# A change to a kernel

A Trainium2 kernel in raw Bass. Each change is traced through the code before it is run; then its result is given, and at the end why.

## The inputs

From the reference program:

~~~python
D_MODEL = 1024
BATCH = 1
SEQ = 256
DEPTH = 2
HEAD_DIM = 64
RMS_EPS = 1e-6
A_WIDTH = D_MODEL // 2
A_HEADS = A_WIDTH // HEAD_DIM
DECAY_LORA = 64
AAA_LORA = 64
GATE_LORA = 128
GN_EPS = 64e-5
B_WIDTH = D_MODEL // 2
B_GROUPS = 4
B_GROUP_DIM = B_WIDTH // B_GROUPS
CHUNK = 128
LN_EPS = 1e-5
OFF_K = A_WIDTH
OFF_V = 2 * A_WIDTH
OFF_W = 3 * A_WIDTH
OFF_A = OFF_W + DECAY_LORA
OFF_G = OFF_A + AAA_LORA
A_COLS = OFF_G + GATE_LORA
IN_COLS = A_COLS + 2 * B_WIDTH
Q_HEADS = D_MODEL // HEAD_DIM
KV_HEADS = 4
Q_PER_KV = Q_HEADS // KV_HEADS
WINDOW = 128
ROPE_THETA = 10000.0
QKV_COLS = (Q_HEADS + 2 * KV_HEADS) * HEAD_DIM
D_FF = 2816
N_EVEN = (DEPTH + 1) // 2
N_ODD = DEPTH // 2
kernel_name = "hybrid_rwkv7_gmlp_swa_macaron"
~~~

The reference program's inputs, by name, type and shape:

~~~text
x: float32 [1, 256, 1024]
positions: int32 [1, 256]
ffn1_norm: float32 [2, 1024]
ffn1_w_gate: float32 [2, 1024, 2816]
ffn1_w_up: float32 [2, 1024, 2816]
ffn1_w_down: float32 [2, 2816, 1024]
mix_norm: float32 [2, 1024]
ffn2_norm: float32 [2, 1024]
ffn2_w_gate: float32 [2, 1024, 2816]
ffn2_w_up: float32 [2, 1024, 2816]
ffn2_w_down: float32 [2, 2816, 1024]
ab_w_in: float32 [1, 1024, 2816]
ab_mu_shift: float32 [1, 1792]
rwkv_w0: float32 [1, 512]
rwkv_w_decay_up: float32 [1, 64, 512]
rwkv_a0: float32 [1, 512]
rwkv_w_aaa_up: float32 [1, 64, 512]
rwkv_w_gate_up: float32 [1, 128, 512]
rwkv_k_k: float32 [1, 512]
rwkv_k_a: float32 [1, 512]
rwkv_r_k: float32 [1, 8, 64]
rwkv_gn_gain: float32 [1, 512]
rwkv_gn_bias: float32 [1, 512]
sg_ln_gain: float32 [1, 512]
sg_ln_bias: float32 [1, 512]
sg_w_spatial: float32 [1, 4, 128, 128]
sg_b_spatial: float32 [1, 4, 128]
ab_w_out: float32 [1, 1024, 1024]
attn_w_qkv: float32 [1, 1024, 1536]
attn_b_qkv: float32 [1, 1536]
attn_q_norm: float32 [1, 64]
attn_k_norm: float32 [1, 64]
attn_sinks: float32 [1, 16]
attn_w_o: float32 [1, 1024, 1024]
attn_b_o: float32 [1, 1024]
~~~

## The kernel

This version passes the check below. Parts that the changes do not touch are left out, as marked.

~~~python
from contextlib import ExitStack
import concourse.bass as bass
from concourse import mybir
F32 = mybir.dt.float32
F32R = mybir.dt.float32r
I32 = mybir.dt.int32
ALU = mybir.AluOpType
ACT = mybir.ActivationFunctionType
AX = mybir.AxisListType.X
P = 128
D = 1024
T = 256
KD = D // P
# ... lines 14 to 16 left out
HD = 64
AH = 8
AW = 512
CT = AW // P
# ... lines 21 to 24 left out
QH = 16
# ... lines 26 to 48 left out
def build(nc, xT, gu_w, down_w, w_in, w_out, w_qkv, w_o, params, consts, positions, w_lora, w_gate,
          w_spatialT, b_spatial, out):
    with ExitStack() as ctx:
# ... lines 52 to 56 left out
        def S(name):
            if name not in sems:
                sems[name] = ctx.enter_context(nc.semaphore(name))
            return sems[name]
# ... lines 61 to 71 left out
        eps = sb("eps", [P, 4])
# ... lines 73 to 76 left out
        def at(name, off, shape, dt=F32):
            n = 4
            for s in shape[1:]:
                n *= s
            assert off % 32 == 0 and off + n <= room - 64, (name, off, n, room)
            return nc.alloc_sbuf_tensor_at(name, shape, dt, offset=base + off)
        KB = 1024
        TEMP = 0
        FREE = 8 * KB
        HOFF = FREE + (room - 64 - 8 * KB - 16 * KB - 44 * KB) // 32 * 32
        AHI = HOFF + 16 * KB
        ALO = AHI + 22 * KB
# ... lines 89 to 97 left out
        lin = [ps(f"lin{i}") for i in range(4)]
        mix = [ps(f"mix{i}") for i in range(4)]
        banks = mix + lin
        def pc(name, j=0, n=1, rows=slice(0, P)):
            return par[rows, PCOLS[name][0] + j:PCOLS[name][0] + j + n]
        def cc(name):
            a, n = CCOLS[name]
            return con[:, a:a + n]
        ident = cc("ident")
# ... lines 107 to 142 left out
        ETs = at("ETs", AHI + 14 * KB, [P, 3, CT, CH])
        Fs = at("Fs", ALO, [P, 3, CT, CH])
        ysum = at("ysum", HOFF, [P, CT, T])
        ysq = at("ysq", HOFF + 4 * KB, [P, CT, T])
        yst = at("yst", HOFF + 8 * KB, [P, 2, T])
        qz = at("qz", FREE, [P, 12, T])
        cosT = at("cosT", FREE + 12 * KB, [P, T])
# ... lines 150 to 165 stand in the diff
            full = (n1 - n0) // 4
            if full >= 2:
                with eng.Fori(0, full) as i:
# ... lines 169 to 176 left out
        GAIN_AFTER = {1: "mix_norm0", 3: "ffn2_norm0", 5: "ffn1_norm1", 7: "mix_norm1", 9: "ffn2_norm1"}
        NORM_NO = {-1: 1, 1: 2, 3: 3, 5: 4, 7: 5, 9: 6}
        HBASE = {-1: 0, 1: 8, 3: 16, 5: 24, 7: 32, 9: 40}
        def steps_to(n):
            return 4 + FIRST[n]
# ... lines 182 to 184 left out
        def _(sp):
            sp.dma_start(x[:, :, :], xT).then_inc(S("x_loaded"), 16)
            sp.dma_start(par[:, :], params).then_inc(S("params_loaded"), 16)
            srcs = {"gu": gu_w, "down": down_w, "w_in": w_in, "w_out": w_out, "qkv": w_qkv, "w_o": w_o}
            for n, (name, steps, tiles, inst) in enumerate(LINEARS):
                g0, src = FIRST[n], srcs[name]
                off = inst * steps if name in ("gu", "down") else 0
                def load(j, q, i):
                    slot = (g0 + q) % 4
                    if n > 0 or q >= 4:
                        sp.wait_ge(S("lo_done"), 2 * (g0 + j - 4) + 2)
# ... lines 196 to 198 left out
                if n == 0:
                    for j in range(4):
                        load(j, j, 0)
                    sp.dma_start(con[:, :], consts).then_inc(S("consts_loaded"), 16)
                    rounds(sp, 4, steps, load)
                else:
                    rounds(sp, 0, steps, load)
                if name == "w_in":
                    sp.wait_ge(S("evacuated"), steps_to(2))
                    sp.dma_start(wsT[:, :, :], w_spatialT).then_inc(S("spatial_loaded"), 16)
# ... lines 209 to 216 stand in the diff
            sp.wait_ge(S("stored"), 16)
        @block.scalar
        def _(act):
            link_at = [0]
            def link(ins):
                link_at[0] += 1
                ins.then_inc(S("act_link"), 1)
                act.wait_ge(S("act_link"), link_at[0])
            def split_hi(n, j, q, i=0):
# ... lines 226 to 228 left out
                for s in range(2):
# ... lines 230 to 233 left out
                    nc.scalar.activation(w_hi[:, (2 * (g0 + q) + s) % 4, 0:tiles * P],
                                         raw[:, slot, s * tiles * P:(s + 1) * tiles * P],
                                         ACT.Copy).then_inc(S("hi_done"), 1)
            def silu(n, j, q):
                m = KF * LINEARS[n][3] + j
                act.wait_ge(S("evacuated"), steps_to(n) + j + 1)
                act.wait_ge(S("act_made"), m + 1)
                nc.scalar.activation(sil[:, q % 2, :], pre[:, q % 2, 0, :], ACT.Silu).then_inc(S("silu_done"), 1)
            def new_h(n, k):
                m = HBASE[n] + k
                nc.scalar.activation(h_hi[:, k, :], x[:, k, :], ACT.Copy,
                                     scale=pc(GAIN_AFTER.get(n, "ffn1_norm0"), k)).then_inc(S("h_hi_done"), 1)
                if m >= 2:
                    act.wait_ge(S("sq_added"), m - 1)
                nc.scalar.activation(sq[:, k % 2, :], x[:, k, :], ACT.Square).then_inc(S("sq_done"), 1)
            def norm_root(no):
# ... lines 250 to 252 left out
                nc.scalar.activation(root[:, :], mix[0][:, 0:T], ACT.Sqrt, scale=1.0 / D,
                                     bias=eps[:, 0:1]).then_inc(S("root_done"), 1)
            def late(n, j, q):
# ... lines 256 to 258 left out
                elif n in GAIN_AFTER:
                    act.wait_ge(S("evacuated"), steps_to(n) + j + 1)
                    for k in ((j,) if name == "down" else (2 * j, 2 * j + 1)):
                        new_h(n, k)
                elif name == "w_in" and j == 3:
                    act.wait_ge(S("evacuated"), steps_to(n) + 4)
                    nc.scalar.activation(zz[:, 18:22, 1:T + 1], zz[:, 18:22, 1:T + 1], ACT.Gelu).then_inc(S("s_gelu"), 1)
                    nc.scalar.activation(zz[:, 14:18, 1:T + 1], zz[:, 14:18, 1:T + 1], ACT.Gelu).then_inc(S("u_gelu"), 1)
                elif name == "w_in" and j == 6:
                    act.wait_ge(S("s_centred"), 1)
                    nc.scalar.activation(gt[:, :, :], zz[:, 18:22, 1:T + 1], ACT.Square).then_inc(S("s_squared"), 1)
                elif name == "w_in" and j == 10:
                    act.wait_ge(S("s_var"), 1)
                    nc.scalar.activation(g_rstd[:, :], mix[1][:, T:2 * T], ACT.Sqrt, scale=1.0 / AW,
                                         bias=eps[:, 1:2]).then_inc(S("s_root"), 1)
                elif name == "qkv":
                    act.wait_ge(S("evacuated"), steps_to(n) + j + 1)
# ... lines 276 to 281 stand in the diff
                    nc.scalar.activation(zz[:, 18 + f, 1:T + 1], zz[:, 18 + f, 1:T + 1], ACT.Identity,
                                         scale=pc("ln_gain", f), bias=pc("ln_bias", f)).then_inc(S("s_normed"), 1)
                act.wait_ge(S("mixed"), ZA)
                nc.scalar.activation(th[0:64, :], zs[0:64, 12, :], ACT.Tanh).then_inc(S("tanh_done"), 1)
                for c in range(CT):
                    nc.scalar.activation(kq[:, c, :], zs[:, 4 + c, :], ACT.Copy, scale=pc("k_k", c)
                                         ).then_inc(S("kq_made"), 1)
                act.wait_ge(S("kq_made"), CT)
                nc.scalar.activation(cs[:, :, :], kq[:, :, :], ACT.Square).then_inc(S("kq_squared"), 1)
                nc.scalar.activation(sgx[:, :], zs[:, 13, :], ACT.Sigmoid).then_inc(S("gate_in"), 1)
                act.wait_ge(S("decay_up"), 1)
                for c in range(CT):
                    nc.scalar.activation(sd[:, c, :], lin[c // 2][:, (c % 2) * T:(c % 2 + 1) * T], ACT.Sigmoid,
                                         bias=pc("w0", c)).then_inc(S("sd_made"), 1)
                act.wait_ge(S("iclr_up"), 1)
                for c in range(CT):
                    nc.scalar.activation(ic[:, c, :], lin[2 + c // 2][:, (c % 2) * T:(c % 2 + 1) * T], ACT.Sigmoid,
                                         bias=pc("a0", c)).then_inc(S("ic_made"), 1)
# ... lines 300 to 302 left out
                for c in range(CT):
                    nc.scalar.activation(BT[:, c, :], ic[:, c, :], ACT.Identity, scale=pc("k_a", c),
                                         bias=kfb[:, c:c + 1]).then_inc(S("kf_made"), 1)
                act.wait_ge(S("kk_sums"), 1)
                nc.scalar.activation(root[:, :], mix[0][:, 0:T], ACT.Sqrt).then_inc(S("kk_root"), 1)
                act.wait_ge(S("cs_made"), 1)
                nc.scalar.activation(ep[:, :, :], cs[:, :, :], ACT.Exp, scale=-KAPPA).then_inc(S("ep_made"), 1)
                act.wait_ge(S("csm_made"), 1)
                nc.scalar.activation(sd[:, :, :], sd[:, :, :], ACT.Exp, scale=-KAPPA).then_inc(S("pprev_made"), 1)
                nc.scalar.activation(cs[:, :, :], cs[:, :, :], ACT.Exp, scale=KAPPA).then_inc(S("en_made"), 1)
                ev = [0]
                def copy(dst, src, wait, value, done):
                    act.wait_ge(S(wait), value)
                    ev[0] += 1
                    nc.scalar.activation(dst, src, ACT.Copy).then_inc(S(done), 1)
# ... lines 318 to 337 left out
                nc.scalar.activation(ysq[:, :, :], Yc[:, :, :], ACT.Square).then_inc(S("y_squared"), 1)
                act.wait_ge(S("y_var"), 1)
                nc.scalar.activation(yst[:, 0, :], mix[0][:, 0:T], ACT.Sqrt, scale=1.0 / HD,
                                     bias=eps[:, 2:3]).then_inc(S("y_root"), 1)
                act.wait_ge(S("y_scaled"), 2)
                for c in range(CT):
                    nc.scalar.activation(Yc[:, c, :], Yc[:, c, :], ACT.Identity, scale=pc("gn_gain", c),
                                         bias=pc("gn_bias", c)).then_inc(S("y_normed"), 1)
                for c in range(2):
                    act.wait_ge(S("y_gated"), c + 1)
# ... lines 348 to 383 stand in the diff
                    if it >= 2:
                        act.wait_ge(S("pv"), it - 1)
                    src = lin[b][:, :].rearrange("p (h k q) -> p h k q", h=2, k=2)
                    nc.scalar.activation(pT[:, b, :, 0:n + 1, :], src[:, :, 0:n + 1, :], ACT.Copy
                                         ).then_inc(S("pT_made"), 1)
                def heads(it):
                    n, c, b = it // 8, it % 8, it % 2
                    act.wait_ge(S("pv"), it + 1)
                    nc.scalar.activation(y_hi[:, c, n * P:(n + 1) * P], lin[2 + b][:, 0:P], ACT.Copy
                                         ).then_inc(S("o_hi_done"), 1)
                exps(0)
                for it in range(16):
                    if it + 1 < 16:
                        exps(it + 1)
# ... lines 398 to 403 stand in the diff
            for k in range(KD):
                new_h(-1, k)
            act.wait_ge(S("setup"), 1)
            for n, (name, steps, tiles, inst) in enumerate(LINEARS):
# ... lines 408 to 414 left out
                    norm_root(NORM_NO[n - 1])
                if name == "gu":
                    def step(j, q, i):
# ... lines 418 to 423 stand in the diff
                        late(n, j - 2, j - 2)
                if name in ("w_in", "qkv"):
                    for j in range(2):
                        late(n, steps - 2 + j, steps - 2 + j)
                    for j in range(2):
                        split_hi(n + 1, j, j)
                    (rwkv_gmlp if name == "w_in" else attention)()
        @block.vector
        def _(dve):
            link_at = [0]
            def link(ins):
                link_at[0] += 1
                ins.then_inc(S("dve_link"), 1)
                dve.wait_ge(S("dve_link"), link_at[0])
# ... lines 438 to 449 left out
            def scale_gu(n, j, q):
# ... lines 451 to 453 left out
                nc.vector.tensor_tensor(pre[:, q % 2, :, :], bank(n, q)[:, :].rearrange("p (a t) -> p a t", a=2),
                                        rB[:, :].unsqueeze(1).to_broadcast([P, 2, T]), ALU.mult
                                        ).then_inc(S("evacuated"), 1)
# ... lines 457 to 462 left out
            def late(n, j, q):
# ... lines 464 to 468 left out
                if name == "down":
                    nc.vector.scalar_tensor_tensor(out=x[:, j, :], in0=src[:, 0:T], scalar=0.5, in1=x[:, j, :],
                                                   op0=ALU.mult, op1=ALU.add).then_inc(S("evacuated"), 1)
                    if n in GAIN_AFTER:
                        new_h_lo(n, j)
                elif name in ("w_out", "w_o"):
                    if name == "w_o" and j == 0:
                        dve.wait_ge(S("b_o_added"), KD)
                    nc.vector.tensor_tensor(x[:, 2 * j:2 * j + 2, :], src[:, :].rearrange("p (a t) -> p a t", a=2),
                                            x[:, 2 * j:2 * j + 2, :], ALU.add).then_inc(S("evacuated"), 1)
                    new_h_lo(n, 2 * j)
                    new_h_lo(n, 2 * j + 1)
                else:
                    if name == "w_in":
                        f = 14 + 2 * j if j < 4 else 2 * (j - 4)
                        dst = zz[:, f:f + 2, 1:T + 1]
                    else:
                        dst = qz[:, 2 * j:2 * j + 2, :]
                    nc.vector.tensor_tensor(dst, src[:, :].rearrange("p (a t) -> p a t", a=2),
                                            rB[:, :].unsqueeze(1).to_broadcast([P, 2, T]), ALU.mult
                                            ).then_inc(S("evacuated"), 1)
# ... lines 490 to 506 left out
            def norm_factor(no):
                dve.wait_ge(S("root_done"), no)
                nc.vector.reciprocal(rB[:, :], root[:, :]).then_inc(S("norm_ready"), 1)
                dve.wait_ge(S("norm_ready"), no)
            def rwkv_gmlp():
# ... lines 512 to 518 left out
                nc.vector.tensor_tensor(wsT[:, :, :], wsT[:, :, :], cc("causal").unsqueeze(1).to_broadcast([P, 4, P]),
                                        ALU.mult).then_inc(S("ws_masked"), 1)
# ... lines 521 to 546 left out
                nc.vector.reciprocal(rB[:, :], root[:, :]).then_inc(S("kk_inv"), 1)
# ... lines 548 to 568 left out
                nc.vector.tensor_tensor(KT[:, :, :], zs[:, 4:8, :], cs[:, :, :], ALU.mult).then_inc(S("K_made"), 1)
                link(nc.vector.tensor_tensor(ic[:, :, :], ic[:, :, :], cs[:, :, :], ALU.mult))
                nc.vector.scalar_tensor_tensor(out=BT[:, :, :], in0=kq[:, :, :], scalar=-1.0, in1=ic[:, :, :],
                                               op0=ALU.mult, op1=ALU.mult).then_inc(S("B_made"), 1)
# ... lines 573 to 578 left out
                for m in range(2):
                    for half in range(2):
# ... lines 581 to 596 left out
                        for r, b in enumerate((mix[3], lin[2], mix[0])):
                            dve.wait_ge(S("z_t"), 5 * u4 + r + 1)
                            nc.vector.tensor_tensor(Zt[:, :, :], v3(b), Zt[:, :, :], ALU.add).then_inc(S("Z_made"), 1)
                            dve.wait_ge(S("Z_made"), 5 * u4 + r + 1)
                        for r, (bx, bz) in enumerate(((mix[2], mix[3]), (lin[1], lin[2]))):
# ... lines 602 to 604 left out
                            nc.vector.tensor_tensor(Zt[:, :, :], v3(bz), Zt[:, :, :], ALU.add).then_inc(S("Z_made"), 1)
                            dve.wait_ge(S("Z_made"), 5 * u4 + 4 + r)
                        dve.wait_ge(S("q_t"), u4 + 1)
                        nc.vector.tensor_tensor(AR[:, cs2, m, 1, :], mix[1][:, 0:2 * P].rearrange("p (c t) -> p c t", c=2),
                                                AR[:, cs2, m, 1, :], ALU.add).then_inc(S("Q_made"), 1)
                        for c2 in range(2):
# ... lines 611 to 614 left out
                            for u in range(4):
                                po, c = 64 * (u % 2), 2 * half + u // 2
                                nc.vector.tensor_tensor(
                                    ETs[po:po + 64, n, c, :], (mix[3], lin[0])[c2][po:po + 64, (u // 2) * CH:(u // 2 + 1) * CH],
                                    ident[po:po + 64, po:po + 64], ALU.add).then_inc(S("E_made"), 1)
# ... lines 620 to 650 left out
                nc.vector.reciprocal(yst[:, 1, :], yst[:, 0, :]).then_inc(S("y_inv"), 1)
                for c in range(2):
                    dve.wait_ge(S("y_spread"), c + 1)
                    nc.vector.tensor_tensor(Yc[:, 2 * c:2 * c + 2, :],
                                            lin[2 + c][:, :].rearrange("p (a t) -> p a t", a=2),
                                            Yc[:, 2 * c:2 * c + 2, :], ALU.mult).then_inc(S("y_scaled"), 1)
                dve.wait_ge(S("y_normed"), CT)
                link(nc.vector.tensor_tensor(Yc[:, :, :], Yc[:, :, :], bonus[:, :, :], ALU.add))
                for c in range(2):
                    dve.wait_ge(S("gate_up"), c + 1)
                    nc.vector.tensor_tensor(Yc[:, 2 * c:2 * c + 2, :],
                                            mix[1 + c][:, :].rearrange("p (a t) -> p a t", a=2),
                                            Yc[:, 2 * c:2 * c + 2, :], ALU.mult).then_inc(S("y_gated"), 1)
                for c in range(2):
                    dve.wait_ge(S("y_hi_done"), c + 1)
# ... lines 666 to 672 stand in the diff
                PI = 3.14159274101257
                dve.wait_ge(S("pos_loaded"), 16)
                link(nc.vector.tensor_copy(posf[:, :], posi[:, :]))
                link(nc.vector.tensor_scalar(posf[:, :], posf[:, :], pc("inv_freq"), None, ALU.mult))
                turns = posi[:, :].bitcast(F32)
                for dst, quarter in ((sinT, 0.0), (cosT, 0.25)):
                    link(nc.vector.tensor_scalar(turns, posf[:, :], 1.0 / 6.283185307179586, quarter, ALU.mult, ALU.add))
                    link(nc.vector.tensor_scalar(turns, turns, ROUND, -ROUND, ALU.add, ALU.add))
                    link(nc.vector.scalar_tensor_tensor(out=dst[:, :], in0=turns, scalar=-C1, in1=posf[:, :],
                                                        op0=ALU.mult, op1=ALU.add))
                    link(nc.vector.scalar_tensor_tensor(out=dst[:, :], in0=turns, scalar=-C2, in1=dst[:, :],
                                                        op0=ALU.mult, op1=ALU.add))
                    link(nc.vector.scalar_tensor_tensor(out=dst[:, :], in0=turns, scalar=-C3, in1=dst[:, :],
                                                        op0=ALU.mult, op1=ALU.add))
                    if quarter:
                        link(nc.vector.tensor_scalar(dst[:, :], dst[:, :], PI / 2, None, ALU.add))
# ... lines 689 to 741 stand in the diff
                    dve.wait_ge(S("o_hi_done"), it + 1)
                    nc.vector.tensor_tensor(y_lo[:, c, n * P:(n + 1) * P], lin[2 + b][:, 0:P],
# ... lines 744 to 752 stand in the diff
                heads_lo(14)
                heads_lo(15)
            for i, e in enumerate((RMS_EPS, LN_EPS, GN_EPS, 0.0)):
                nc.vector.memset(eps[:, i:i + 1], e).then_inc(S("setup_parts"), 1)
            nc.vector.memset(ones[:, :], 1.0).then_inc(S("setup"), 1)
            nc.vector.memset(root[:, :], 1.0).then_inc(S("evacuated"), 4)
# ... lines 759 to 762 left out
            for n, (name, steps, tiles, inst) in enumerate(LINEARS):
# ... lines 764 to 770 left out
                    norm_factor(NORM_NO[n - 1])
                if name == "gu":
                    def step(j, q, i):
# ... lines 774 to 783 stand in the diff
                    for j in range(2):
                        split_lo(n + 1, j, j)
                    (rwkv_gmlp if name == "w_in" else attention)()
# ... lines 787 to 789 left out
        def _(pool):
# ... lines 791 to 831 left out
            for n, (name, steps, tiles, inst) in enumerate(LINEARS):
# ... lines 833 to 837 left out
                elif name == "w_in":
                    pool.wait_ge(S("zz_zeroed"), 1)
                    for j in range(4, 11):
                        pool.wait_ge(S("evacuated"), steps_to(n) + j + 1)
# ... lines 842 to 846 left out
        def _(pe):
            mm = nc.tensor.matmul
# ... lines 849 to 859 left out
            def step(n, j, q, i=0):
                name, _, tiles, inst = LINEARS[n]
                g0 = FIRST[n]
                b = lin[(g0 + q) % 4]
                pe.wait_ge(S("evacuated"), g0 + j + 1)
                for s in range(2):
                    pe.wait_ge(S("lo_done"), 2 * (g0 + j) + s + 1)
                    sub = (2 * (g0 + q) + s) % 4
                    if name == "down":
                        ready = (lambda k: pe.wait_ge(S("a_ready"), KF * inst + k + 1)) if q == 0 else None
                        products(b[:, 0:T], sub, 0, tiles, a_hi, a_lo, s * tiles, s == 1, s == 0, ready)
                    elif name in ("w_out", "w_o"):
                        products(b[:, s * T:(s + 1) * T], sub, 0, tiles, y_hi, y_lo, 0, True, True, None)
                    else:
                        ready = (lambda k: pe.wait_ge(S("h_ready"), HBASE[n - 1] + k + 1)) if q == 0 and s == 0 else None
                        products(b[:, s * T:(s + 1) * T], sub, 0, tiles, h_hi, h_lo, 0, True, True, ready)
            def stats(no):
                pe.wait_ge(S("sq_added"), 8 * no)
                pe.wait_ge(S("setup"), 1)
                mm(mix[0][:, 0:T], ones[:, :], ssq[:, 0, :], start=True, stop=True).then_inc(S("stats_done"), 1)
# ... lines 880 to 890 left out
            def rwkv_gmlp():
                pe.wait_ge(S("consts_loaded"), 16)
                pe.wait_ge(S("evacuated"), steps_to(3))
# ... lines 894 to 1060 left out
                for c in range(CT):
                    ins = mm(mix[0][32 * c:32 * c + 32, 0:T], cc("pick"), ysq[:, c, :], start=True, stop=True)
                ins.then_inc(S("y_var"), 1)
                pe.wait_ge(S("y_inv"), 1)
                for c in range(2):
                    for a in range(2):
                        ins = mm(lin[2 + c][:, a * T:(a + 1) * T], cc("spread")[:, (2 * c + a) * P:(2 * c + a + 1) * P],
                                 yst[:, 1, :], start=True, stop=True)
# ... lines 1069 to 1123 stand in the diff
                    pe.wait_ge(S("pT_made"), it + 1)
                    if it >= 2:
                        pe.wait_ge(S("o_lo_done"), it - 1)
                    for p in range(2):
                        kv = 2 * (c // 4) + p
                        for k in range(n + 1):
                            ins = mm(lin[2 + b][64 * p:64 * p + 64, 0:P], v_tok[:, k, kv * HD:(kv + 1) * HD],
# ... lines 1131 to 1139 stand in the diff
                values(15)
                pe.wait_ge(S("o_lo_done"), 16)
            pe.wait_ge(S("setup"), 1)
            for n, (name, steps, tiles, inst) in enumerate(LINEARS):
                step(n, 0, 0)
                if n - 1 in NORM_NO:
                    stats(NORM_NO[n - 1])
                step(n, 1, 1)
                if name == "w_in":
                    for j in range(2, steps):
                        step(n, j, j)
                        during_w_in(j)
# ... lines 1152 to 1161 stand in the diff
    return AR[:, :, :, which, :]
def constants():
    import numpy as np
    c = np.zeros((P, NCON), np.float32)
    def put(name, a):
        c[:, CCOLS[name][0]:CCOLS[name][0] + CCOLS[name][1]] = a
    i, j = np.arange(P)[:, None], np.arange(P)[None, :]
    put("ident", i == j)
    put("head_ones", i // HD == j // HD)
    swap = np.zeros((P, P))
# ... lines 1172 to 1186 left out
    pick = np.zeros((P, 32))
# ... lines 1188 to 1190 left out
    spread = np.zeros((P, CT, P))
# ... lines 1192 to 1196 left out
def kernel(x, positions, ffn1_norm, ffn1_w_gate, ffn1_w_up, ffn1_w_down, mix_norm,
# ... lines 1198 to 1217 left out
    for wg, wu in ((ffn1_w_gate[0], ffn1_w_up[0]), (ffn2_w_gate[0], ffn2_w_up[0]),
                   (ffn1_w_gate[1], ffn1_w_up[1]), (ffn2_w_gate[1], ffn2_w_up[1])):
        g, u = tiles(wg, P), tiles(wu, P)
        gu.append(np.stack([g, u], 2).reshape(KF, P, 2 * KD * P))
    down = [tiles(w, P).reshape(KD, P, KF * P)
            for w in (ffn1_w_down[0], ffn2_w_down[0], ffn1_w_down[1], ffn2_w_down[1])]
    w_in = A(ab_w_in[0])
# ... lines 1225 to 1231 stand in the diff
    for layer in range(2):
        put(f"ffn1_norm{layer}", feature(ffn1_norm[layer]))
        put(f"mix_norm{layer}", feature(mix_norm[layer]))
        put(f"ffn2_norm{layer}", feature(ffn2_norm[layer]))
    for name, v in (("mu", ab_mu_shift), ("w0", rwkv_w0), ("a0", rwkv_a0), ("k_k", rwkv_k_k), ("k_a", rwkv_k_a),
                    ("r_k", rwkv_r_k), ("gn_gain", rwkv_gn_gain), ("gn_bias", rwkv_gn_bias), ("ln_gain", sg_ln_gain),
                    ("ln_bias", sg_ln_bias), ("b_o", attn_b_o)):
        put(name, feature(A(v)[0]))
    put("b_qkv", feature(A(attn_b_qkv)[0][qcols]))
    put("q_norm", np.tile(A(attn_q_norm)[0], 2)[:, None])
    put("k_norm", np.tile(A(attn_k_norm)[0], 2)[:, None])
# ... lines 1243 to 1262 left out
    args, ins = {}, {}
# ... lines 1264 to 1272 left out
~~~

## The check

Each version is built for the chip and then run in the instruction-level simulator with its race detector on. The run must end, and the outputs must be finite and agree with the reference within bounds. A version can fail by a data race, a semaphore race, a deadlock, NaN or inf, wrong values, a read of memory that it has not written, or a refusal by the build. The simulator fills memory that was never written with NaN and refuses most reads of bytes that still belong to an earlier tile.

## Change 1, to the kernel above

~~~diff
--- before.py
+++ after.py
@@ -150,16 +150,17 @@
         sinT = at("sinT", FREE + 13 * KB, [P, T])
         posf = at("posf", FREE + 14 * KB, [P, T])
         posi = at("posi", FREE + 15 * KB, [P, T], I32)
+        swap = at("swap", FREE + 16 * KB, [P, 2, P])
+        sm = at("sm", FREE + 17 * KB, [P, 8, 16])
+        rq = at("rq", FREE + 17 * KB + 512, [P, 2, QH])
+        trot = at("trot", FREE + 18 * KB, [P, 2, 2, T])
+        v_tok = at("v_tok", FREE + 22 * KB, [P, 2, T])
+        rk = at("rk", FREE + 24 * KB, [P, 2, T])
         qr = at("qr", AHI, [P, 10, T])
-        qsq = at("qsq", HOFF, [P, 10, T])
-        v_tok = at("v_tok", AHI + 10 * KB, [P, 2, T])
-        rq = at("rq", AHI + 12 * KB, [P, 2, QH])
-        rk = at("rk", AHI + 13 * KB, [P, 2, T])
-        trot = at("trot", ALO + 8 * KB, [P, 2, T])
-        sc = at("sc", ALO + 10 * KB, [P, 2, 2, T])
-        pT = at("pT", ALO + 14 * KB, [P, 2, 2, 2, P])
-        sm = at("sm", ALO + 18 * KB, [P, 16, 16])
-        att = at("att", TEMP, [P, 2, T])
+        qsq = at("qsq", ALO + 8 * KB, [P, 10, T])
+        NSC = 4
+        sc = at("sc", HOFF, [P, NSC, 2, T])
+        pT = at("pT", HOFF + 8 * KB, [P, 2, 2, 2, P])
         YSB = [(lin[0], lin[1]), (lin[2], lin[3]), (mix[0], mix[1])]
         block = ctx.enter_context(nc.Block())
         def rounds(eng, n0, n1, body):
@@ -209,8 +210,7 @@
                     sp.dma_start(bsp[:, :, :], b_spatial).then_inc(S("spatial_loaded"), 16)
                     sp.dma_start(lora[:, :], w_lora).then_inc(S("lora_loaded"), 16)
                     sp.dma_start(wgate[:, :], w_gate).then_inc(S("lora_loaded"), 16)
-                if name == "qkv":
-                    sp.wait_ge(S("evacuated"), steps_to(8))
+                if n == 6:
                     sp.dma_start(posi[:, :], positions).then_inc(S("pos_loaded"), 16)
             sp.wait_ge(S("evacuated"), steps_to(11) + LINEARS[11][1])
             sp.dma_start(out, x[:, :, :]).then_inc(S("stored"), 16)
@@ -276,6 +276,10 @@
                     for f in (2 * j, 2 * j + 1):
                         nc.scalar.activation(qz[:, f, :], qz[:, f, :], ACT.Identity,
                                              bias=pc("b_qkv", f)).then_inc(S("qkv_biased"), 1)
+                    if j != 1:
+                        act.wait_ge(S("qkv_biased"), 2 * j + 2)
+                        nc.scalar.activation(qsq[:, max(2 * j - 2, 0):max(2 * j - 2, 0) + 2, :], qz[:, 2 * j:2 * j + 2, :],
+                                             ACT.Square).then_inc(S("q_squared"), 1)
             def rwkv_gmlp():
                 act.wait_ge(S("s_scaled"), 1)
                 for f in range(4):
@@ -348,36 +352,21 @@
                     nc.scalar.activation(y_hi[:, 2 * c:2 * c + 2, :], Yc[:, 2 * c:2 * c + 2, :], ACT.Copy
                                          ).then_inc(S("y_hi_done"), 1)
             def attention():
-                act.wait_ge(S("angles"), 1)
-                nc.scalar.activation(sinT[:, :], sinT[:, :], ACT.Sin).then_inc(S("rope_tables"), 1)
-                nc.scalar.activation(cosT[:, :], cosT[:, :], ACT.Sin).then_inc(S("rope_tables"), 1)
-                act.wait_ge(S("qkv_biased"), 12)
-                nc.scalar.activation(qsq[:, :, :], qz[:, 0:10, :], ACT.Square).then_inc(S("q_squared"), 1)
-                act.wait_ge(S("q_squared"), 1)
-                for f in range(10):
-                    nc.scalar.activation(qz[:, f, :], qz[:, f, :], ACT.Copy,
-                                         scale=pc("q_norm" if f < 8 else "k_norm")).then_inc(S("q_gained"), 1)
                 act.wait_ge(S("q_sums"), 2)
+                nc.scalar.activation(rk[0:64, 0, :], mix[0][0:64, T:2 * T], ACT.Sqrt, scale=1.0 / HD,
+                                     bias=eps[0:64, 0:1]).then_inc(S("rk_root"), 1)
                 nc.scalar.activation(rq[:, :, :], mix[0][:, 0:2 * QH].rearrange("p (m h) -> p m h", m=2), ACT.Sqrt,
                                      scale=1.0 / HD, bias=eps[:, 0:1]).then_inc(S("rq_root"), 1)
-                nc.scalar.activation(rk[0:64, 0, :], mix[1][0:64, 0:T], ACT.Sqrt, scale=1.0 / HD,
-                                     bias=eps[0:64, 0:1]).then_inc(S("rk_root"), 1)
-                act.wait_ge(S("v_t"), 1)
-                nc.scalar.activation(v_tok[:, :, :], mix[3][:, :].rearrange("p (m f) -> p m f", m=2), ACT.Copy
-                                     ).then_inc(S("v_tok_made"), 1)
-                for f in range(KD):
-                    nc.scalar.activation(x[:, f, :], x[:, f, :], ACT.Identity, bias=pc("b_o", f)
-                                         ).then_inc(S("b_o_added"), 1)
                 def exps(it):
-                    n, c, b = it // 8, it % 8, it % 2
+                    n, c, b, sb_ = it // 8, it % 8, it % 2, it % NSC
                     W = P * (n + 1)
                     act.wait_ge(S("max_made"), it + 1)
                     for p in range(2):
-                        nc.scalar.activation(sc[:, b, p, 0:W], sc[:, b, p, 0:W], ACT.Exp,
-                                             bias=sm[:, 2, 2 * b + p:2 * b + p + 1],
-                                             accum_out=sm[:, 3, 2 * b + p:2 * b + p + 1]).then_inc(S("exp_made"), 1)
-                        nc.scalar.activation(sm[:, 4, 2 * b + p:2 * b + p + 1], pc("sinks", 2 * c + p), ACT.Exp,
-                                             bias=sm[:, 2, 2 * b + p:2 * b + p + 1]).then_inc(S("exp_made"), 1)
+                        st = 2 * sb_ + p
+                        nc.scalar.activation(sc[:, sb_, p, 0:W], sc[:, sb_, p, 0:W], ACT.Exp, bias=sm[:, 2, st:st + 1],
+                                             accum_out=sm[:, 3, st:st + 1]).then_inc(S("exp_made"), 1)
+                    nc.scalar.activation(sm[:, 4, 2 * sb_:2 * sb_ + 2], sm[:, 7, 2 * sb_:2 * sb_ + 2], ACT.Exp
+                                         ).then_inc(S("exp_made"), 1)
                 def probs(it):
                     n, b = it // 8, it % 2
                     act.wait_ge(S("p_t"), it + 1)
@@ -398,6 +387,9 @@
                     probs(it)
                     if it >= 1:
                         heads(it - 1)
+                    if it < KD:
+                        nc.scalar.activation(x[:, it, :], x[:, it, :], ACT.Identity, bias=pc("b_o", it)
+                                             ).then_inc(S("b_o_added"), 1)
                 heads(15)
             act.wait_ge(S("x_loaded"), 16)
             act.wait_ge(S("params_loaded"), 16)
@@ -418,6 +410,10 @@
                         split_hi(n, j, q, i)
                         silu(n, j - 2, q - 2)
                     rounds(act, 2, steps, step)
+                    if n == 6:
+                        act.wait_ge(S("angles"), 1)
+                        nc.scalar.activation(sinT[:, :], sinT[:, :], ACT.Sin).then_inc(S("rope_tables"), 1)
+                        nc.scalar.activation(cosT[:, :], cosT[:, :], ACT.Sin).then_inc(S("rope_tables"), 1)
                 else:
                     for j in range(2, steps):
                         split_hi(n, j, j)
@@ -666,7 +662,7 @@
                     nc.vector.tensor_tensor(y_lo[:, 2 * c:2 * c + 2, :], Yc[:, 2 * c:2 * c + 2, :],
                                             y_hi[:, 2 * c:2 * c + 2, :].bitcast(F32), ALU.subtract
                                             ).then_inc(S("y_lo_done"), 1)
-            def attention():
+            def rope_angles():
                 C1, C2 = 6.28125, 0.0019350051879882812
                 C3 = 6.283185307179586 - C1 - C2
                 ROUND = 12582912.0
@@ -689,53 +685,69 @@
                     link(nc.vector.tensor_scalar(dst[:, :], dst[:, :], PI, -PI, ALU.min, ALU.max))
                 link(nc.vector.tensor_scalar(sm[:, 0, :], pc("sinks", 0, QH), -1.0, None, ALU.mult))
                 nc.vector.memset(sm[:, 5, :], 0.0).then_inc(S("angles"), 1)
+                for which, name in enumerate(("q_norm", "k_norm")):
+                    nc.vector.tensor_scalar(swap[:, which, :], cc("rope_swap"), pc(name), None, ALU.mult
+                                            ).then_inc(S("swap_made"), 1)
+            def rope(k):
+                j = (0, 2, 3, 4, 5)[k]
+                f = 2 * j
+                dst = qr[:, (8 if j == 0 else f - 4):(8 if j == 0 else f - 4) + 2, :]
+                dve.wait_ge(S("qkv_biased"), f + 2)
+                dve.wait_ge(S("rope_tables"), 2)
+                link(nc.vector.scalar_tensor_tensor(out=dst, in0=qz[:, f:f + 2, :], scalar=pc("k_norm" if j == 0 else "q_norm"),
+                                                    in1=cosT[:, :].unsqueeze(1).to_broadcast([P, 2, T]),
+                                                    op0=ALU.mult, op1=ALU.mult))
+                dve.wait_ge(S("rot_t"), k + 1)
+                nc.vector.tensor_tensor(trot[:, k % 2, :, :], mix[1 + k % 2][:, :].rearrange("p (a t) -> p a t", a=2),
+                                        sinT[:, :].unsqueeze(1).to_broadcast([P, 2, T]), ALU.mult
+                                        ).then_inc(S("rot_used"), 1)
+                dve.wait_ge(S("rot_used"), k + 1)
+                nc.vector.tensor_tensor(dst, dst, trot[:, k % 2, :, :], ALU.add).then_inc(S("roped"), 1)
+            def during_qkv(j):
+                if j == 5:
+                    dve.wait_ge(S("v_t"), 1)
+                    nc.vector.tensor_copy(v_tok[:, :, :], mix[3][:, :].rearrange("p (m f) -> p m f", m=2)
+                                          ).then_inc(S("v_tok_made"), 1)
+                    rope(0)
+            def attention():
+                for k in range(1, 5):
+                    rope(k)
+                dve.wait_ge(S("rk_root"), 1)
+                nc.vector.reciprocal(rk[0:64, 1, :], rk[0:64, 0, :]).then_inc(S("rk_made"), 1)
                 dve.wait_ge(S("rq_root"), 1)
                 link(nc.vector.reciprocal(rq[:, :, :], rq[:, :, :]))
                 link(nc.vector.tensor_scalar(rq[:, :, :], rq[:, :, :], HD ** -0.5, None, ALU.mult))
-                dve.wait_ge(S("rk_root"), 1)
-                nc.vector.reciprocal(rk[0:64, 1, :], rk[0:64, 0, :]).then_inc(S("rk_made"), 1)
                 dve.wait_ge(S("rk_spread"), 1)
-                dve.wait_ge(S("q_gained"), 10)
-                nc.vector.tensor_tensor(qz[:, 8:10, :], mix[2][:, :].rearrange("p (a t) -> p a t", a=2), qz[:, 8:10, :],
+                dve.wait_ge(S("roped"), 5)
+                nc.vector.tensor_tensor(qr[:, 8:10, :], mix[3][:, :].rearrange("p (a t) -> p a t", a=2), qr[:, 8:10, :],
                                         ALU.mult).then_inc(S("k_scaled"), 1)
-                dve.wait_ge(S("k_scaled"), 1)
-                dve.wait_ge(S("rope_tables"), 2)
-                for c in (4, 0, 1, 2, 3):
-                    two = slice(2 * c, 2 * c + 2)
-                    link(nc.vector.tensor_tensor(qr[:, two, :], qz[:, two, :],
-                                                 cosT[:, :].unsqueeze(1).to_broadcast([P, 2, T]), ALU.mult))
-                    k = (4, 0, 1, 2, 3).index(c)
-                    dve.wait_ge(S("rot_t"), k + 1)
-                    nc.vector.tensor_tensor(trot[:, :, :], (lin[0], lin[1])[k % 2][:, :].rearrange("p (a t) -> p a t", a=2),
-                                            sinT[:, :].unsqueeze(1).to_broadcast([P, 2, T]), ALU.mult
-                                            ).then_inc(S("rot_used"), 1)
-                    dve.wait_ge(S("rot_used"), k + 1)
-                    nc.vector.tensor_tensor(qr[:, two, :], qr[:, two, :], trot[:, :, :], ALU.add
-                                            ).then_inc(S("roped"), 1)
-                    dve.wait_ge(S("roped"), k + 1)
                 def scores(it):
-                    n, c, b = it // 8, it % 8, it % 2
+                    n, c, b, sb_ = it // 8, it % 8, it % 2, it % NSC
                     W = P * (n + 1)
                     mask = cc("window")[:, 2 * P - W:2 * P]
                     dve.wait_ge(S("scores_t"), it + 1)
-                    if it >= 2:
-                        dve.wait_ge(S("p_t"), it - 1)
+                    if it >= NSC:
+                        dve.wait_ge(S("p_t"), it - NSC + 1)
                     for p in range(2):
-                        link(nc.vector.scalar_tensor_tensor(out=sc[:, b, p, 0:W], in0=mix[2 * b + p][:, 0:W],
-                                                            scalar=rq[:, n, 2 * c + p:2 * c + p + 1], in1=mask,
-                                                            op0=ALU.mult, op1=ALU.add))
-                    link(nc.vector.tensor_reduce(sm[:, 1, 2 * b:2 * b + 2], sc[:, b, :, 0:W], AX, ALU.max, negate=True))
-                    nc.vector.tensor_tensor(sm[:, 2, 2 * b:2 * b + 2], sm[:, 1, 2 * b:2 * b + 2],
-                                            sm[:, 0, 2 * c:2 * c + 2], ALU.min).then_inc(S("max_made"), 1)
+                        i = nc.vector.scalar_tensor_tensor(out=sc[:, sb_, p, 0:W], in0=mix[2 * b + p][:, 0:W],
+                                                           scalar=rq[:, n, 2 * c + p:2 * c + p + 1], in1=mask,
+                                                           op0=ALU.mult, op1=ALU.add)
+                        i.then_inc(S("masked"), 1)
+                    dve.wait_ge(S("masked"), 2 * it + 2)
+                    st = slice(2 * sb_, 2 * sb_ + 2)
+                    link(nc.vector.tensor_reduce(sm[:, 1, st], sc[:, sb_, :, 0:W], AX, ALU.max, negate=True))
+                    link(nc.vector.tensor_tensor(sm[:, 2, st], sm[:, 1, st], sm[:, 0, 2 * c:2 * c + 2], ALU.min))
+                    nc.vector.tensor_tensor(sm[:, 7, st], sm[:, 2, st], pc("sinks", 2 * c, 2), ALU.add
+                                            ).then_inc(S("max_made"), 1)
                 def normalise(it):
-                    n, c, b = it // 8, it % 8, it % 2
+                    n, c, b, sb_ = it // 8, it % 8, it % 2, it % NSC
                     W = P * (n + 1)
-                    dve.wait_ge(S("exp_made"), 4 * it + 4)
-                    link(nc.vector.tensor_tensor(sm[:, 5, 2 * b:2 * b + 2], sm[:, 3, 2 * b:2 * b + 2],
-                                                 sm[:, 4, 2 * b:2 * b + 2], ALU.add))
-                    link(nc.vector.reciprocal(sm[:, 6, 2 * b:2 * b + 2], sm[:, 5, 2 * b:2 * b + 2]))
+                    st = slice(2 * sb_, 2 * sb_ + 2)
+                    dve.wait_ge(S("exp_made"), 3 * it + 3)
+                    link(nc.vector.tensor_tensor(sm[:, 5, st], sm[:, 3, st], sm[:, 4, st], ALU.add))
+                    link(nc.vector.reciprocal(sm[:, 6, st], sm[:, 5, st]))
                     for p in range(2):
-                        nc.vector.tensor_scalar(sc[:, b, p, 0:W], sc[:, b, p, 0:W], sm[:, 6, 2 * b + p:2 * b + p + 1],
+                        nc.vector.tensor_scalar(sc[:, sb_, p, 0:W], sc[:, sb_, p, 0:W], sm[:, 6, 2 * sb_ + p:2 * sb_ + p + 1],
                                                 None, ALU.mult).then_inc(S("p_made"), 1)
                 def heads_lo(it):
                     n, c, b = it // 8, it % 8, it % 2
@@ -744,9 +756,10 @@
                                             y_hi[:, c, n * P:(n + 1) * P].bitcast(F32), ALU.subtract
                                             ).then_inc(S("o_lo_done"), 1)
                 scores(0)
+                scores(1)
                 for it in range(16):
-                    if it + 1 < 16:
-                        scores(it + 1)
+                    if it + 2 < 16:
+                        scores(it + 2)
                     normalise(it)
                     if it >= 2:
                         heads_lo(it - 2)
@@ -774,10 +787,14 @@
                         split_lo(n, j, q, i)
                         scale_gu(n, j - 2, q - 2)
                     rounds(dve, 2, steps, step)
+                    if n == 6:
+                        rope_angles()
                 else:
                     for j in range(2, steps):
                         split_lo(n, j, j)
                         late(n, j - 2, j - 2)
+                        if name == "qkv":
+                            during_qkv(j)
                 if name in ("w_in", "qkv"):
                     for j in range(2):
                         late(n, steps - 2 + j, steps - 2 + j)
@@ -1069,55 +1086,68 @@
                     ins.then_inc(S("y_spread"), 1)
                 pe.wait_ge(S("y_lo_done"), 2)
                 pe.wait_ge(S("u_used"), 1)
+            def rot(k):
+                f = 2 * (0, 2, 3, 4, 5)[k]
+                pe.wait_ge(S("swap_made"), 2)
+                pe.wait_ge(S("qkv_biased"), f + 2)
+                if k >= 2:
+                    pe.wait_ge(S("rot_used"), k - 1)
+                mm(mix[1 + k % 2][:, :], swap[:, 1 if k == 0 else 0, :], qz[:, f:f + 2, :], start=True, stop=True
+                   ).then_inc(S("rot_t"), 1)
+            def q_sums(c):
+                for m in range(2):
+                    ins = mm(mix[0][:, m * QH + 2 * c:m * QH + 2 * c + 2], qsq[:, 2 + c, m * P:(m + 1) * P],
+                             cc("pick")[:, 0:2], start=True, stop=True)
+                return ins
+            def during_qkv(j):
+                if j == 3:
+                    pe.wait_ge(S("qkv_biased"), 4)
+                    for m in range(2):
+                        for c in range(2):
+                            ins = nc.tensor.transpose(mix[3][:, (2 * m + c) * P:(2 * m + c + 1) * P],
+                                                      qz[:, 2 + c, m * P:(m + 1) * P], ident)
+                    ins.then_inc(S("v_t"), 1)
+                    rot(0)
+                if j == 5:
+                    rot(1)
             def attention():
-                pe.wait_ge(S("q_squared"), 1)
                 pe.wait_ge(S("norm_ready"), 5)
-                for m in range(2):
-                    for c in range(8):
-                        ins = mm(mix[0][:, m * QH + 2 * c:m * QH + 2 * c + 2], qsq[:, c, m * P:(m + 1) * P],
-                                 cc("pick")[:, 0:2], start=True, stop=True)
+                rot(2)
+                rot(3)
+                rot(4)
+                pe.wait_ge(S("q_squared"), 5)
+                for c in range(2):
+                    ins = mm(mix[0][32 * c:32 * c + 32, T:2 * T], cc("pick"), qsq[:, c, :], start=True, stop=True)
                 ins.then_inc(S("q_sums"), 1)
+                for c in range(8):
+                    ins = q_sums(c)
+                ins.then_inc(S("q_sums"), 1)
+                pe.wait_ge(S("rk_made"), 1)
+                pe.wait_ge(S("v_tok_made"), 1)
                 for c in range(2):
-                    ins = mm(mix[1][32 * c:32 * c + 32, 0:T], cc("pick"), qsq[:, 8 + c, :], start=True, stop=True)
-                ins.then_inc(S("q_sums"), 1)
-                for m in range(2):
-                    for c in range(2):
-                        ins = nc.tensor.transpose(mix[3][:, (2 * m + c) * P:(2 * m + c + 1) * P],
-                                                  qz[:, 10 + c, m * P:(m + 1) * P], ident)
-                ins.then_inc(S("v_t"), 1)
-                pe.wait_ge(S("rk_made"), 1)
-                for c in range(2):
-                    ins = mm(mix[2][:, c * T:(c + 1) * T], cc("spread")[0:64, c * P:(c + 1) * P], rk[0:64, 1, :],
+                    ins = mm(mix[3][:, c * T:(c + 1) * T], cc("spread")[0:64, c * P:(c + 1) * P], rk[0:64, 1, :],
                              start=True, stop=True)
                 ins.then_inc(S("rk_spread"), 1)
                 pe.wait_ge(S("k_scaled"), 1)
-                pe.wait_ge(S("q_gained"), 10)
                 pe.wait_ge(S("evacuated"), steps_to(9))
-                for k, c in enumerate((4, 0, 1, 2, 3)):
-                    if k >= 2:
-                        pe.wait_ge(S("rot_used"), k - 1)
-                    mm(lin[k % 2][:, :], cc("rope_swap"), qz[:, 2 * c:2 * c + 2, :], start=True, stop=True
-                       ).then_inc(S("rot_t"), 1)
-                pe.wait_ge(S("roped"), 5)
-                pe.wait_ge(S("v_tok_made"), 1)
                 def scores(it):
                     n, c, b = it // 8, it % 8, it % 2
                     if it >= 2:
-                        pe.wait_ge(S("max_made"), it - 1)
+                        pe.wait_ge(S("masked"), 2 * it - 2)
                     for p in range(2):
                         r = slice(64 * p, 64 * p + 64)
                         ins = mm(mix[2 * b + p][:, 0:P * (n + 1)], qr[r, c, n * P:(n + 1) * P],
                                  qr[r, 8 + c // 4, 0:P * (n + 1)], start=True, stop=True)
                     ins.then_inc(S("scores_t"), 1)
                 def transposes(it):
-                    n, b = it // 8, it % 2
+                    n, b, sb_ = it // 8, it % 2, it % NSC
                     pe.wait_ge(S("p_made"), 2 * it + 2)
                     if it >= 2:
                         pe.wait_ge(S("pT_made"), it - 1)
                     for p in range(2):
                         for k in range(n + 1):
                             ins = nc.tensor.transpose(lin[b][:, (2 * p + k) * P:(2 * p + k + 1) * P],
-                                                      sc[:, b, p, k * P:(k + 1) * P], ident)
+                                                      sc[:, sb_, p, k * P:(k + 1) * P], ident)
                     ins.then_inc(S("p_t"), 1)
                 def values(it):
                     n, c, b = it // 8, it % 8, it % 2
@@ -1131,9 +1161,10 @@
                                      pT[:, b, p, k, :], start=k == 0, stop=k == n)
                     ins.then_inc(S("pv"), 1)
                 scores(0)
+                scores(1)
                 for it in range(16):
-                    if it + 1 < 16:
-                        scores(it + 1)
+                    if it + 2 < 16:
+                        scores(it + 2)
                     transposes(it)
                     if it >= 1:
                         values(it - 1)
@@ -1152,10 +1183,13 @@
                     rwkv_gmlp()
                 elif name == "down":
                     rounds(pe, 2, steps, lambda j, q, i: step(n, j, q, i))
+                elif name == "qkv":
+                    for j in range(2, steps):
+                        step(n, j, j)
+                        during_qkv(j)
+                    attention()
                 else:
                     rounds(pe, 2, steps, lambda j, q, i: step(n, j, q, i))
-                    if name == "qkv":
-                        attention()
 def v3(bank):
     return bank[:, :].rearrange("p (u t) -> p u t", u=4)
 def tok4(AR, which):
@@ -1225,7 +1259,7 @@
     w_in = np.concatenate([w_in[:, ZA * P:], w_in[:, :ZA * P]], 1)
     order = [h for half in range(2) for i in range(4) for h in (8 * half + i, 8 * half + 4 + i)]
     cols = np.concatenate([np.arange(h * HD, (h + 1) * HD) for h in order])
-    qcols = np.concatenate([cols, np.arange(QH * HD, 12 * P)])
+    qcols = np.concatenate([np.arange(QH * HD, 12 * P), cols])
     par = np.zeros((P, NPAR), np.float32)
     def put(name, a):
         par[:, PCOLS[name][0]:PCOLS[name][0] + PCOLS[name][1]] = a
~~~

### Trace

1. The hunks in order.
- Layout: `swap`, `sm`, `rq`, `trot`, `v_tok`, `rk` go to FREE+16 to +26 KB; `qsq` to ALO+8 KB; `sc` (4 slots) to HOFF, `pT` to HOFF+8 KB; `att` goes.
- SP: `posi` is loaded after the loads of n == 6, without its wait.
- ACT `late`: squares per qkv step, `q_squared` five times.
- ACT `attention`: sines, gains, v copy and b_o pass leave; `rk` root reads mix[0][0:64, T:2T]; `exps` makes three increments.
- ACT loop: `b_o` per `it`. ACT n == 6: sines.
- DVE: `rope_angles` at n == 6, `swap_made`, `rope(k)`, `during_qkv`, scores two ahead, `masked`, `sm` row 7.
- PE: `rot`, `q_sums`, `during_qkv`, reordered `attention`.
- Host: `qcols` puts K and V first.

2. Feature order. `np.arange(1024, 1536)` is four tiles: K in f = 0,1, V in 2,3, Q in 4..11. The bias uses `A(attn_b_qkv)[0][qcols]` and `pc("b_qkv", f)`. V transposes read `qz[:, 2 + c]`. `rope(0)` goes to qr[8:10]; k = 1..4 have f = 4,6,8,10 and dst 0,2,4,6. That matches scores, which read `qr[r, c]` and `qr[r, 8 + c // 4]`. The packing of w_qkv itself is left out.

3. Squares. `max(2j-2, 0)`: j=0 gives qsq 0:2 (K); j=2,3,4,5 give 2:4 to 8:10. `q_sums(c)` reads `qsq[:, 2 + c]` and the K sums read `qsq[:, c]` for c = 0,1. Each square waits `2 * j + 2`, the exact bias count. There are five increments, and PE waits `q_squared` 5.

4. Space. qz takes 12 KB from FREE, then four 1 KB tables to +16. swap is 1 KB (+16 to +17); sm 8*16*4 = 512 B; rq at +17.5 KB is 128 B; trot 4 KB to +22; v_tok to +24; rk to +26. sc is 4*2*256*4 = 8 KB and pT 4 KB, inside the 16 KB at HOFF. qsq ends at ALO+18 of 22 KB. The size of FREE depends on `room`, whose definition is left out.

5. Do the tables at FREE+12 to +17.5 overwrite live data during n = 6? The last SP loads of n = 6 wait on `lo_done` from DVE splits of that same linear, so DVE has left `rwkv_gmlp` and consumed all of w_out and down 5. The printed FREE tenants are attention buffers. The full list is left out, so nothing more is read from it.

6. Can n = 6 deadlock? SP's last load waits for splits four steps back. DVE finishes all n = 6 splits, then waits `pos_loaded`, which SP reaches. ACT waits `angles` after its own splits; `rope_angles` needs only links, params, consts and positions. `angles` sits on a memset behind linked writes. The sines then run, and `rope(0)` waits `rope_tables` 2. This place is sound.

7. Gain algebra. `swap` scales row k of the stationary operand by gain k, so the product equals the swap of the gained vector. The cosine term is (qz*gain)*cos. K's 1/rms is per head and token, hence common to both terms, and can follow rope. The squares still use ungained, biased values.

8. PE during qkv. At j=3 PE waits `qkv_biased` 4, needing ACT `late(8,1)`, issued after `split_hi(3)`, and DVE `late(8,1)`, after `split_lo(3)`. Both need only PE steps already issued. At j=5, `rot(1)` waits 6, from `late(8,2)`. DVE's `during_qkv(5)` needs `v_t` and `rot_t` 1, issued by PE at j=3. There is no cycle. The stats of norm 5 use only mix[0]; V uses mix[3], rot mix[1] and mix[2].

9. Rot buffers: k = 0,2,4 use mix[1], k = 1,3 mix[2]. `rot(2)` waits `rot_used` 1, `rot(3)` waits 2, `rot(4)` waits 3: each is the read of k-2. trot is written in one instruction and read after `rot_used` k+1. Does overwriting trot[0] at k=2 race with the add of k=0? Both are DVE, a strict FIFO queue, and the linked product of rope(1) was waited for after that add was issued. `roped` 5 guards the K scaling. The bank reads are thus separated from the matmuls.

10. mix[0]: sums of Q use columns 0..31, K columns 256..511 on partitions 0..63. Each matmul is its own group, so the zero-region clearing that the Trainium skill's PSUM page describes loses nothing; data stay. PE first waits `norm_ready` 5, and ACT reads only after `q_sums` 2, the last PE write there. mix[3] is rewritten after `v_tok_made`. scores(0) and scores(1) touch all four banks after `k_scaled`, which follows both roots, all rot reads and the mix[3] read by DVE itself.

11. Does sc overwrite h_hi too early? DVE writes it after `scores_t` 1, issued after all qkv products on PE, whose matmuls complete in order. pT is written after `p_t` 1. ALO+8 is written after `evacuated` for a qkv step, so down 7 has finished with a_lo.

12. Loop, first trips. PE scores(2) waits `masked` 2, from DVE scores(0). DVE scores(2) waits `scores_t` 3; normalise(0) waits `exp_made` 3; ACT exps(0) gives two plus one. transposes(0) waits `p_made` 2. DVE scores(4) waits `p_t` 1.
Middle, DVE it=6: scores(8) waits `p_t` 5, i.e. transposes(4), needing `p_made` 10 from normalise(4). heads_lo(4) waits `o_hi_done` 5; PE values(4) runs in trip 5 after scores(7) (`masked` 12, from scores(5)) and transposes(5) (`p_made` 12). All are already provided.
Last: scores(15) is issued in trip 13; heads_lo(14) and (15) follow as before.

13. Slots. scores(it) reuses slot it-4 and waits `p_t` it-3, exactly transposes(it-4). Its sm columns 2*sb_..+1 reach 7, within 16. exps(it) overwrites rows 3 and 4 only after max_made it+1, issued behind normalise(it-3) on DVE. Row 2 is linked before row 7, so `max_made` covers both. Row 7 is sink - M, replacing the former bias form with the same value.

14. PE now waits `masked` instead of `max_made`. Is any read of mix later? The reduce reads sc, after `masked` 2*it+2. Nothing else reads the bank.

15. b_o: eight adds in trips 0..7. DVE's w_o evacuation waits `b_o_added` KD, so the residual is complete. The removed `roped` PE wait is subsumed by `k_scaled`; `q_gained` goes with the ACT gains.

16. No step leads to a failure. The riskiest access is the early write of tables into FREE during n = 6, ordered by the `lo_done` waits in `load` and by `pos_loaded`; next is the four-slot sc, closed by `dve.wait_ge(S("p_t"), it - NSC + 1)`. The forecast is a pass, with the omitted layout lines as the remaining doubt.

Verdict before the run: it passes the check (chance of passing: 86 in 100).

### Result

The version passed the check.

## Why change 1 passed

A near version deadlocked:

~~~text
DeadlockException: Deadlock detected!
simulate(): machine quiescent with 43 timeline(s) still parked — deadlock:
  core 0 I-1635: parked on SemWait { wait: SyncWait { sync_type: semaphore, id: 108, ant_name: Some("evacuated"), wait_mode: sem_ge_imm, wait_value: Some(111), wait_reg: None }, receive_overhead_ns: 8 }
  core 0 I-3046: parked on SemWait { wait: SyncWait { sync_type: semaphore, id: 228, ant_name: Some("v_t"), wait_mode: sem_ge_imm, wait_value: Some(1), wait_reg: None }, receive_overhead_ns: 7 }
[cut]
~~~

From that version to this one:

~~~diff
--- before.py
+++ after.py
@@ -705,12 +705,12 @@
                 nc.vector.tensor_tensor(dst, dst, trot[:, k % 2, :, :], ALU.add).then_inc(S("roped"), 1)
             def during_qkv(j):
-                if j == 2:
+                if j == 5:
                     dve.wait_ge(S("v_t"), 1)
                     nc.vector.tensor_copy(v_tok[:, :, :], mix[3][:, :].rearrange("p (m f) -> p m f", m=2)
                                           ).then_inc(S("v_tok_made"), 1)
-                if j >= 2:
-                    rope((0, 0, 0, 1, 2, 3)[j])
+                    rope(0)
             def attention():
-                rope(4)
+                for k in range(1, 5):
+                    rope(k)
                 dve.wait_ge(S("rk_root"), 1)
                 nc.vector.reciprocal(rk[0:64, 1, :], rk[0:64, 0, :]).then_inc(S("rk_made"), 1)
~~~

The riskiest place is the DVE waiting inside the qkv loop for work that depends on its own later evacuations. PE issues `v_t` at j == 3 after `pe.wait_ge(S("qkv_biased"), 4)`. The fourth bias needs ACT's `late(8, 1)`, which waits for `evacuated` at `steps_to(n) + j + 1`. The DVE supplies that value in its own `late(8, 1)`, in loop trip j == 3.

In the near version, the DVE ran `dve.wait_ge(S("v_t"), 1)` at j == 2, just after `late(8, 0)`, so `late(8, 1)` lay behind the wait. The message shows both ends: one wait for `evacuated` 111 and one for `v_t` 1. With 22, 8, 11, 4, 22, 8, 22 and 8 steps before qkv (likely, since `LINEARS` is not printed), `steps_to(8)` is 109, so 111 is exactly the second qkv evacuation.

Here `if j == 5:` places the wait after `late(8, 3)`. The biases, `v_t` and `rot_t` 1 can then all arrive. `rope(1)` to `rope(3)` moved behind the last `late` too, where `rope(4)` already stood. In the near version, `rope(1)` at j == 3 waited for `qkv_biased` 6, which needs `late(8, 2)` from trip 4: a second cycle by the code (not run). The rule comes from the code: a wait cannot be met by work queued behind it on the same engine.

The trace in hindsight. The forecast was right. Step 8 decided it: it put the DVE's `late(8,1)` right after `split_lo(3)`, traced bias 4 through ACT to PE, and found `v_t` and `rot_t` 1 available to `during_qkv(5)`. It did not say that the same wait at j == 2 would close a cycle. Step 5, on the FREE tenants, and step 11, on what the HOFF and ALO regions held before, rested partly on left-out layout lines, as did the sum in step 4 for lack of `room`. The pass settles those doubts for the simulator: no refusal for space, no race and no stale read was reported. It settles nothing about the chip.

To carry over. When work of a later phase is moved into a producing loop, check for each new wait that all work of the waiting engine that it depends on, through the other engines, stands earlier in that engine's own program order.
